# A change to a kernel

A Trainium2 kernel in Tile for eight cores. Each change is traced through the code before it is run; then its result is given, and at the end why.

## The inputs

From the reference program:

~~~python
D_MODEL = 1024
BATCH = 1
SEQ = 256
DEPTH = 2
N_MIXERS = 2
N_ATTN_LAYERS = (DEPTH + 1) // 2
N_RET_LAYERS = DEPTH // 2
NORM_EPS = 1e-6
N_NORMS = 6
D_FF = 2816
DILATED_GROUPS = ((128, 1), (512, 4), (2048, 16))
N_GROUPS = len(DILATED_GROUPS)
H_A = 16
DH_A = 64
D_A = H_A * DH_A
ATTN_IN_COLS = N_GROUPS * 3 * D_A
BLK = 64
NEG_INF = -1e30
NUM_BUCKETS = 32
REL_MAX_DISTANCE = 1024
H_R = 4
DK_R = D_MODEL // H_R
DV_R = 2 * D_MODEL // H_R
D_V = H_R * DV_R
RET_IN_COLS = 2 * H_R * DK_R + 3 * D_V
RET_CHUNK = 128
ROPE_BASE = 10000.0
kernel_name = "hybrid_dilated_attn_retention_macaron"
_drawn_inputs = setup_float32
def setup_float32(seed: int = 0) -> dict:
    key = jax.random.key(0)
    ks = jax.random.split(key, 12)
    f32 = jnp.float32
    x = jax.random.normal(ks[0], (BATCH, SEQ, D_MODEL), f32)
    norm_gains = 1.0 + 0.05 * jax.random.normal(ks[1], (DEPTH, N_NORMS, D_MODEL), f32)
    ffn_w_gate = jax.random.normal(ks[2], (DEPTH, 2, D_MODEL, D_FF), f32) * D_MODEL ** -0.5
    ffn_w_up = jax.random.normal(ks[3], (DEPTH, 2, D_MODEL, D_FF), f32) * D_MODEL ** -0.5
    ffn_w_down = jax.random.normal(ks[4], (DEPTH, 2, D_FF, D_MODEL), f32) * D_FF ** -0.5
    attn_w_in = jax.random.normal(ks[5], (N_ATTN_LAYERS, D_MODEL, ATTN_IN_COLS), f32) * D_MODEL ** -0.5
    attn_w_out = jax.random.normal(ks[6], (N_ATTN_LAYERS, D_A, D_MODEL), f32) * D_A ** -0.5
    rel_bias = 0.5 * jax.random.normal(ks[7], (N_GROUPS * H_A, NUM_BUCKETS), f32)
    ret_w_in = jax.random.normal(ks[8], (N_RET_LAYERS, D_MODEL, RET_IN_COLS), f32) * D_MODEL ** -0.5
    ret_w_out = jax.random.normal(ks[9], (N_RET_LAYERS, D_V, D_MODEL), f32) * D_V ** -0.5
    base = -(5.0 + jnp.arange(H_R, dtype=f32)) * math.log(2.0)
    ret_decay_logit = base[None, None, :] + 0.1 * jax.random.normal(ks[10], (N_RET_LAYERS, 2, H_R), f32)
    return {"x": x, "norm_gains": norm_gains, "ffn_w_gate": ffn_w_gate, "ffn_w_up": ffn_w_up,
            "ffn_w_down": ffn_w_down, "attn_w_in": attn_w_in, "attn_w_out": attn_w_out,
            "rel_bias": rel_bias, "ret_w_in": ret_w_in, "ret_w_out": ret_w_out,
            "ret_decay_logit": ret_decay_logit}
def setup_float32(seed=0):
    import zlib
    import numpy as np
    out = dict(_drawn_inputs(seed))
    spreads = {}
    factors = {}
    for name, (base, spread) in spreads.items():
        noise = np.random.default_rng([zlib.crc32(name.encode()), seed]).standard_normal(out[name].shape)
        drawn = base * np.exp(spread * noise) if base else spread * noise
        out[name] = __import__('jax').numpy.asarray(drawn.astype(out[name].dtype))
    for name, factor in factors.items():
        out[name] = (out[name] * factor).astype(out[name].dtype)
    return out
def setup_inputs():
    return {k: jnp.asarray(v).astype(jnp.bfloat16) for k, v in setup_float32(0).items()}
~~~

## The kernel

This version passes the check below.

~~~python
import math
import numpy as np
import concourse.bass as bass
import concourse.tile as tile
from concourse import mybir
G8 = [list(range(8))]
BF = mybir.dt.bfloat16
F32 = mybir.dt.float32
I32 = mybir.dt.int32
A = mybir.AluOpType
AF = mybir.ActivationFunctionType
AX = mybir.AxisListType
EPS = 1e-6
MAGIC = 1597463007.0
_C = (1.87625699, -1.25139632, 0.375139998)
CR = _C[2]
K0, K1 = _C[0] / CR, _C[1] / CR
D = 1024
FF = 352
CH = ((0, 128), (128, 128), (256, 96))
def input_shard_spec():
    c8 = ("core_a", "core_b", "hbm")
    return {
        "ffn_w_gate": (None, None, None, c8),
        "ffn_w_up": (None, None, None, c8),
        "ffn_w_down": (None, None, c8, None),
        "attn_w_out": (None, c8, None),
        "ret_w_out": (None, ("core_a", "core_b"), None),
        "ret_decay_logit": (None, None, ("core_a", "core_b")),
    }
def _bf16(a):
    import ml_dtypes
    return np.ascontiguousarray(np.asarray(a, dtype=np.float32).astype(ml_dtypes.bfloat16))
def _buckets(rel):
    half, max_exact = 16, 8
    n = np.abs(rel)
    large = max_exact + (np.log(np.maximum(n, 1) / max_exact) / np.log(1024 / max_exact) * (half - max_exact)).astype(
        np.int64
    )
    large = np.minimum(large, half - 1)
    return (rel > 0) * half + np.where(n < max_exact, n, large)
def _bias_table():
    variants = [(0, -1), (0, 0), (0, 1), (1, 0), (2, 0)]
    out = np.zeros((33, 5, 256), np.float32)
    dil = (1, 4, 16)
    for v, (g, sh) in enumerate(variants):
        for m in range(256):
            delta = 2 * (m - 127) + sh
            ok = delta % dil[g] == 0 and abs(delta) <= 64 * dil[g] and m < 255
            if ok:
                out[int(_buckets(np.array([delta]))[0]), v, m] = 1.0
            else:
                out[32, v, m] = -1e30
    return out
def _rope_tables():
    inv = 1.0 / (10000.0 ** np.linspace(0.0, 1.0, 128))
    inv = inv.astype(np.float32)
    out = np.zeros((2, 128, 2, 128), np.float32)
    for t in range(2):
        pos = (2 * np.arange(128) + t).astype(np.float32)
        ang = (inv[:, None] * pos[None, :]).astype(np.float32)
        out[t, :, 0] = np.cos(ang.astype(np.float64))
        out[t, :, 1] = np.sin(ang.astype(np.float64))
    return out
def _decay_tables():
    out = np.zeros((2, 128, 4, 2, 128), np.float32)
    j = np.arange(128)[:, None]
    i = np.arange(128)[None, :]
    for t in range(2):
        for s in range(2):
            diff = 2 * (i - j) + t - s
            out[t, :, 0, s] = np.maximum(diff, 0)
            out[t, :, 1, s] = (diff >= 0) / 16.0
            out[t, :, 2, s] = np.maximum(-diff, 0)
            out[t, :, 3, s] = (diff <= 0) / 16.0
    return out
def kernel(tc: tile.TileContext, ins: dict, outs: list) -> None:
    nc = tc.nc
    consts = dict(
        bias=nc.inline_tensor(_bf16(_bias_table().reshape(33, 1280)), name="bias_onehot"),
        rope=nc.inline_tensor(np.ascontiguousarray(_rope_tables().reshape(256, 256)), name="rope_tab"),
        decay=nc.inline_tensor(_bf16(_decay_tables().reshape(256, 1024)), name="decay_tab"),
        ident=nc.inline_tensor(
            _bf16(np.concatenate([np.eye(128), np.eye(128)[::-1]], axis=1)), name="ident_tab"
        ),
    )
    with (
        tc.sbuf_pool(name="wts", bufs=1) as wp,
        tc.sbuf_pool(name="wk", bufs=2) as wk,
        tc.psum_pool(name="ps", bufs=1) as ps,
        tc.tile_pool(name="dr", bufs=1, space=bass.MemoryType.DRAM) as dr,
        tc.manual_schedule(
            engines={mybir.EngineType.PE, mybir.EngineType.DVE, mybir.EngineType.Activation}
        ),
    ):
        _body(tc, ins, outs, consts, wp, wk, ps, dr)
def _body(tc, ins, outs, consts, wp, wk, ps, dr):
    nc = tc.nc
    PE, V, S, Gp, SY = nc.tensor, nc.vector, nc.scalar, nc.gpsimd, nc.sync
    pid = SY.partition_id()
    own_t = SY.snap(pid % 2)
    head = SY.snap(pid // 2)
    flight = []
    def ld(out, in_, depth=3):
        d = SY.dma_start(out=out, in_=in_)
        if len(flight) >= depth:
            tc.add_manual_dep(
                d.ins,
                flight[-depth],
                mybir.DependencyInfo(mybir.DependencyClass.Sync, mybir.DependencyReason.DATA),
                reason="loads in flight",
            )
        flight.append(d.ins.name)
    xin = wp.tile([128, 2, D], BF, name="xin")
    xsrc = ins["x"][0].rearrange("(i t) d -> i t d", t=2)
    ld(xin[:, 0], xsrc[:, 0], 9)
    idt = wp.tile([128, 256], BF, name="idt")
    ld(idt[:], consts["ident"][:, :], 9)
    ident, flip = idt[:, 0:128], idt[:, 128:256]
    dl = wp.tile([1, 2], BF, name="dl")
    ld(dl[:], ins["ret_decay_logit"][0].rearrange("a b -> b a"), 9)
    ld(xin[:, 1], xsrc[:, 1], 9)
    graw = wp.tile([128, 12, 8], BF, name="graw")
    gsrc = ins["norm_gains"].rearrange("l n (p k) -> p (l n) k", k=8)
    with nc.allow_non_contiguous_dma(reason="small gain table"):
        ld(graw[:, 0:1], gsrc[:, 0:1], 9)
    wg, wu, wd = {}, {}, {}
    queue = []
    def ldq(out, in_):
        queue.append((out, in_))
    def pump(n, after=None):
        for _ in range(min(n, len(queue))):
            out, in_ = queue.pop(0)
            d = SY.dma_start(out=out, in_=in_)
            if after is not None:
                tc.add_manual_dep(
                    d.ins,
                    after.ins.name,
                    mybir.DependencyInfo(mybir.DependencyClass.Sync, mybir.DependencyReason.DATA),
                    reason="loads follow an exchange",
                )
    def load_ffn(l, f, ld, extra=None):
        slot = l * 2 + f if l * f == 0 else 0
        g_ = wp.tile([128, 8, FF], BF, name=f"wg{l}{f}", tag=f"wg{slot}")
        u_ = wp.tile([128, 8, FF], BF, name=f"wu{l}{f}", tag=f"wu{slot}")
        d_ = wp.tile([128, 3, D], BF, name=f"wd{l}{f}", tag=f"wd{slot}")
        for dst, src in ((g_, ins["ffn_w_gate"]), (u_, ins["ffn_w_up"])):
            sv = src[l, f].rearrange("(p k) f -> p k f", k=8)
            for k in range(0, 8, 4):
                ld(dst[:, k : k + 4], sv[:, k : k + 4])
        if extra is not None:
            extra()
        ds_ = ins["ffn_w_down"][l, f]
        for c, (c0, n) in enumerate(CH):
            ld(d_[:n, c], ds_[c0 : c0 + n])
        wg[l, f], wu[l, f], wd[l, f] = g_, u_, d_
    xown = wp.tile([32, D], BF, name="xown")
    oh = wp.tile([33, 1280], BF, name="oh")
    rb = wp.tile([33, 3, 2], BF, name="rb")
    V.memset(rb[32:33], 1.0)
    def load_small():
        ld(xown[:], ins["x"][0, bass.ds(pid * 32, 32), :], 9)
        ld(oh[:], consts["bias"][:, :], 9)
        with nc.allow_non_contiguous_dma(reason="small tables"):
            for g in range(3):
                ld(rb[0:32, g], ins["rel_bias"][bass.ds(pid * 2 + 16 * g, 2), :].rearrange("r b -> b r"), 9)
            ld(graw[:, 1:12], gsrc[:, 1:12], 9)
    load_ffn(0, 0, lambda o, i: ld(o, i, 9), load_small)
    wqkv = wp.tile([128, 9, 8, 128], BF, name="wqkv")
    qsrc = ins["attn_w_in"][0].rearrange("(p k) (c f) -> p c k f", k=8, f=1024)
    for n, c in enumerate((1, 0, 4, 3, 7, 6, 2, 5, 8)):
        (ldq if n >= 4 else ld)(wqkv[:, c], qsrc[:, c, :, bass.ds(pid * 128, 128)])
    wao = wp.tile([128, D], BF, name="wao")
    bias = wp.tile([128, 2, 6, 128], BF, name="bias")
    scr = dr.tile([10, 256], BF, name="scr")
    tbs = wp.tile([2, 5, 256], BF, name="tbs")
    def load_bias():
        SY.dma_start(out=scr[:].rearrange("(h v) m -> h v m", h=2), in_=tbs[:])
        for h in range(2):
            SY.dma_start(
                out=bias[:, h, 0:5],
                in_=bass.AP(scr[:].tensor, scr[:].offset + h * 1280, [[1, 128], [256, 5], [1, 128]]),
            )
    def queue_rest():
        ldq(wao[:], ins["attn_w_out"][0])
        load_ffn(0, 1, ldq)
        ldq(dtab[:], consts["decay"][bass.ds(own_t * 128, 128), :].rearrange("p (c s n) -> p c s n", c=4, s=2))
        load_ffn(1, 0, ldq)
        ldq(rtab[:], consts["rope"][:, :].rearrange("(t p) (c n) -> p t c n", t=2, c=2))
        ldq(rtq[:], consts["rope"][bass.ds(own_t * 128, 128), :].rearrange("p (c n) -> p c n", c=2))
        rsrc = ins["ret_w_in"][0].rearrange("(p k) f -> p k f", k=8)
        for t_, base, n in ((wrk, 1024, 256), (wrv, 2048, 512), (wrq, 0, 256), (wrf, 4096, 512), (wrb, 6144, 512)):
            step = 1024 // n
            for k in range(0, 8, step):
                ldq(t_[:, k : k + step], rsrc[:, k : k + step, bass.ds(head * n + base, n)])
        for c in range(4):
            ldq(wro[:, c], ins["ret_w_out"][0, c * 128 : c * 128 + 128])
        load_ffn(1, 1, ldq)
    rtab = wp.tile([128, 2, 2, 128], F32, name="rtab")
    rtq = wp.tile([128, 2, 128], F32, name="rtq")
    dtab = wp.tile([128, 4, 2, 128], BF, name="dtab")
    wrq = wp.tile([128, 8, 256], BF, name="wrq")
    wrk = wp.tile([128, 8, 256], BF, name="wrk")
    wrr = wp.tile([128, 3, 8, 512], BF, name="wrr")
    wrv, wrf, wrb = (wrr[:, i] for i in range(3))
    wro = wp.tile([128, 4, D], BF, name="wro")
    ones = wp.tile([128, 128], BF, name="ones")
    V.memset(ones[:], 1.0 / D)
    one = wp.tile([128, 128], BF, name="one")
    V.memset(one[:], 1.0)
    onesf = wp.tile([128, 128], F32, name="onesf")
    V.memset(onesf[:], 1.0)
    onef = onesf[0:1, 0:1]
    epsr = wp.tile([1, 128], F32, name="epsr")
    V.memset(epsr[:], EPS)
    onerow = onesf[0:1, 0:16]
    def warm(n):
        pw = ps.tile([128, 4, 128], F32, name="pw", tag="gu", bufs=3)
        for i in range(n):
            PE.matmul(
                pw[:], ones[:], ones[:].unsqueeze(1).to_broadcast([128, 4, 128]), start=(i == 0), stop=(i == n - 1)
            )
    def table(func, after):
        d = S.preload_act_table(func)
        if after is not None:
            tc.add_manual_dep(
                d.ins,
                after.ins.name,
                mybir.DependencyInfo(mybir.DependencyClass.NoSync, mybir.DependencyReason.DATA),
                reason="table order",
            )
    def newton(m, n, fill=()):
        fill = list(fill)
        def tmp(nm):
            return wk.tile([128, n], F32, name=nm, tag=f"{nm}_{n}")
        def gap():
            if fill:
                fill.pop(0)()
        y, a, z, p1, r = (tmp(x) for x in ("nw_y", "nw_a", "nw_z", "nw_p", "nw_r"))
        V.tensor_scalar(
            out=y[:].bitcast(I32), in0=m.bitcast(I32), scalar1=-0.5, scalar2=MAGIC, op0=A.mult, op1=A.add
        )
        V.tensor_tensor(out=a[:], in0=y[:], in1=y[:], op=A.mult)
        V.tensor_tensor(out=z[:], in0=a[:], in1=m, op=A.mult)
        gap()
        V.scalar_tensor_tensor(out=p1[:], in0=z[:], scalar=K1, in1=z[:], op0=A.add, op1=A.mult)
        gap()
        V.scalar_tensor_tensor(out=r[:], in0=p1[:], scalar=K0, in1=y[:], op0=A.add, op1=A.mult)
        while fill:
            gap()
        return r
    table(AF.Exp, None)
    warm(5)
    pdl = ps.tile([128, 2], F32, name="pdl", tag="st", bufs=2)
    PE.matmul(pdl[:], one[0:1, :], dl[:], start=True, stop=True)
    edl = wp.tile([128, 2], F32, name="edl")
    d = S.activation(out=edl[:], in_=pdl[:], func=AF.Exp)
    table(AF.Ln, d)
    lg = wp.tile([128, 2], F32, name="lg")
    d = S.activation(out=lg[:], in_=edl[:], func=AF.Ln, scale=-1.0, bias=1.0)
    gain = wp.tile([128, 12, 8], F32, name="gain")
    V.tensor_copy(gain[:, 0], graw[:, 0])
    def gb(l, n):
        return gain[:, l * 6 + n].unsqueeze(2)
    def gb2(l, n):
        return gain2[:, l * 6 + n].unsqueeze(2)
    def new_hm():
        return wk.tile([128, 2, 8, 128], BF, name="hm")
    def kj(hm, t, k):
        return hm[:, t].rearrange("p r (k j) -> p r k j", k=8)[:, :, k, :]
    def jk(hm, t, k):
        return hm[:, t].rearrange("p r (j k) -> p (r j) k", k=8)[:, :, k]
    hm0 = wk.tile([128, 8, 2, 128], BF, name="hm")
    for t in range(2):
        src = xin[:, t].rearrange("i (p k) -> i k p", k=8)
        for hf in range(2):
            tag, bufs = (("dn", 2), ("dn", 2), ("sm", 1), ("st", 2))[t * 2 + hf]
            pt = ps.tile([128, 4, 128], BF, name="pt", tag=tag, bufs=bufs)
            for k in range(4):
                PE.transpose(pt[:, k], src[:, hf * 4 + k], ident)
            if hf == 0:
                V.tensor_tensor(
                    out=hm0[:, 0:4, t], in0=pt[:], in1=gain[:, 0, 0:4].unsqueeze(2).to_broadcast([128, 4, 128]),
                    op=A.mult,
                )
            else:
                for k in range(4):
                    d = S.activation(
                        out=hm0[:, 4 + k, t], in_=pt[:, k], func=AF.Copy, scale=gain[:, 0, 4 + k : 5 + k]
                    )
        if t == 0:
            warm(2)
    ssq = wp.tile([128, 2], F32, name="ssq")
    xsq, xsq2 = (wrr[:, i, 0:2].rearrange("p a b -> p (a b)") for i in range(2))
    d = S.activation(out=xsq, in_=xin[:, 0], func=AF.Square, accum_out=ssq[:, 0:1])
    table(AF.Silu, d)
    V.scalar_tensor_tensor(
        out=xsq2, in0=xin[:, 1], scalar=1.0, in1=xin[:, 1], op0=A.mult, op1=A.mult, accum_out=ssq[:, 1:2]
    )
    ms0 = wp.tile([128, 2], F32, name="ms0")
    V.tensor_scalar(out=ms0[:], in0=ssq[:], scalar1=1.0 / D, scalar2=EPS, op0=A.mult, op1=A.add)
    r0 = newton(ms0[:], 2)
    r0d = wk.tile([128, 2, 128], F32, name="r0d", tag="f256", bufs=5)
    for t in range(2):
        V.tensor_scalar(out=r0d[:, t], in0=ident, scalar1=r0[:, t : t + 1], scalar2=None, op0=A.mult)
    for i, f in ((1, 0.5 * CR), (2, 1.0), (3, CR), (4, 1.0), (5, 0.5 * CR), (6, 1.0), (7, 0.5 * CR), (8, 1.0),
                 (9, CR), (10, 1.0), (11, 0.5 * CR)):
        Gp.tensor_scalar(out=gain[:, i], in0=graw[:, i], scalar1=f, scalar2=None, op0=A.mult)
    gain2 = wp.tile([128, 11, 8], F32, name="gain2")
    Gp.tensor_tensor(out=gain2[:], in0=gain[:, 0:11], in1=gain[:, 1:12], op=A.mult)
    def exchange(dst, src, stream, **how):
        with tc.collective(replica_groups=G8, shared_outs=[dst], sems=1, stream=stream) as cc:
            (sem,) = cc.sems
            inc = cc.remote_dma_broadcast_einops(dst, src, remote_sem=sem, **how)
            cc.wait_inc(sem, inc, acquire=[dst])
    def a2a(part, t):
        recv = wk.tile([128, 8, 128], BF, name=f"recv{t}", bufs=1)
        exchange(recv[:], part[:].rearrange("p s k j -> p s (k j)"), f"s{t}", rearrange="R p S f -> S p R f")
        return recv
    def ag(dst, src, stream):
        exchange(dst, src, stream, repeat="R p f -> S p R f")
    def evict_part(pds, part):
        ev = []
        for q in range(2):
            o = part[:, :, q * 4 : q * 4 + 4, :].rearrange("p s k j -> p k s j")
            i = pds[q][:].rearrange("p k (s j) -> p k s j", s=8)
            ev.append(V.tensor_copy(o, i) if q == 0 else S.activation(out=o, in_=i, func=AF.Copy))
        return ev
    def new_pds():
        return [ps.tile([128, 4, 128], F32, name=f"pd{q}", tag="dn", bufs=2) for q in range(2)]
    xT = [None, None]
    def own_rows():
        pto = ps.tile([128, 8, 32], BF, name="pto", tag="st", bufs=2)
        osrc = xown[:].rearrange("r (p k) -> r k p", k=8)
        for k in range(8):
            PE.transpose(pto[:, k], osrc[:, k], ident[0:32, 0:32])
        for t in range(2):
            x_ = wk.tile([128, 8, 16], F32, name=f"xT{t}")
            V.tensor_copy(x_[:], pto[:].rearrange("p k (j t) -> p t k j", t=2)[:, t])
            xT[t] = x_
    B3 = [128, 8, 16]
    def mean_sq(src, t, eps):
        st = ps.tile([128, 16], F32, name="st", tag="st", bufs=2)
        PE.matmul(st[:], epsr[:], eps, start=True, stop=False)
        sq = wk.tile(B3, BF, name=f"sq{t}")
        S.activation(out=sq[:], in_=src, func=AF.Square)
        def mm():
            for k in range(8):
                PE.matmul(st[:], ones[:], sq[:, k], start=False, stop=(k == 7))
            return st
        return mm
    def residual_gain(t, pre):
        xg = wk.tile(B3, F32, name=f"xg{t}", bufs=1)
        Gp.tensor_tensor(out=xg[:], in0=xT[t][:], in1=gb(*pre).to_broadcast(B3), op=A.mult)
        return xg
    def chain(t, recv, slots, post, pre, m_prev, nxt, mixer=False, loads=0):
        hm, s, ms = nxt
        if pre is not None:
            xg = residual_gain(t, pre)
        sm = ps.tile(B3, F32, name="sm", tag="sm", bufs=1)
        for n, r in enumerate(slots):
            PE.matmul(
                sm[:], ident, recv[:, r].rearrange("p (k j) -> p k j", k=8),
                start=(n == 0), stop=(n == len(slots) - 1),
            )
        mm = mean_sq(sm[:], t, onerow if m_prev is None else m_prev[0:1, :])
        if pre is not None:
            hgg = wk.tile(B3, F32, name=f"hgg{t}", bufs=1)
            V.tensor_tensor(out=hgg[:], in0=sm[:], in1=gb2(*post).to_broadcast(B3), op=A.mult)
        hg = wk.tile(B3, F32, name=f"hg{t}", bufs=1)
        V.tensor_tensor(out=hg[:], in0=sm[:], in1=gb(*post).to_broadcast(B3), op=A.mult)
        fill = yield
        st = mm()
        rs = newton(st[:], 16, fill or ())
        rb_ = rs[:].unsqueeze(1).to_broadcast(B3)
        if pre is not None:
            hr2 = wk.tile(B3, F32, name=f"hr2{t}", bufs=1)
            V.tensor_tensor(out=hr2[:], in0=hgg[:], in1=rb_, op=A.mult)
            snd = wk.tile([128, 128], BF, name=f"snd{t}")
            so = snd[:].rearrange("p (j k) -> p k j", k=8) if mixer else snd[:].rearrange("p (k j) -> p k j", k=8)
            d = V.tensor_tensor(out=so, in0=hr2[:], in1=xg[:], op=A.add)
            ag(hm[:, t], snd[:], f"s{t}")
            pump(loads, d)
        yield
        hr = wk.tile(B3, F32, name=f"hr{t}", bufs=1)
        V.tensor_tensor(out=hr[:], in0=hg[:], in1=rb_, op=A.mult)
        x_ = wk.tile(B3, F32 if pre is not None else BF, name=f"xT{t}" if pre is not None else f"xo{t}")
        V.tensor_tensor(out=x_[:], in0=hr[:], in1=xT[t][:], op=A.add)
        xT[t] = x_
        if pre is not None:
            mm2 = mean_sq(x_[:], t, onerow)
        yield
        if pre is not None:
            st2 = mm2()
        fill = yield
        if pre is not None:
            r2 = newton(st2[:], 16, fill or ())
            ag(s[:, t], r2[:], f"q{t}")
            S.copy(ms[t][:], st2[0:1, :])
        yield
    def run(gen):
        for _ in gen:
            pass
    def out_rows(t):
        row = wk.tile([16, 128, 8], BF, name="row")
        for hf in range(2):
            pr = ps.tile([16, 4, 128], BF, name="pr", tag="gu", bufs=3)
            for k in range(4):
                PE.transpose(pr[:, k], xT[t][:, hf * 4 + k], ident)
            o = row[:, :, hf * 4 : hf * 4 + 4].rearrange("r p k -> r k p")
            if hf == 0:
                V.tensor_copy(o, pr[:])
            else:
                S.activation(out=o, in_=pr[:], func=AF.Copy)
        big = (wqkv, wrr)[t][0:16].rearrange("p a b c -> p (a b c)")[:, 0 : 8 * D]
        every = big.rearrange("p (r d) -> p r d", r=8)
        ag(every, row[:].rearrange("r p k -> r (p k)"), f"s{t}")
        SY.dma_start(out=outs[0][0].rearrange("(r j t) d -> t j r d", r=8, t=2)[t], in_=every)
    def new_stage():
        return (
            new_hm(),
            wk.tile([128, 2, 8, 16], F32, name="sall"),
            [wk.tile([1, 16], F32, name=f"ms{t}") for t in range(2)],
        )
    def gate_up(l, f, t, stage):
        hm, s, _ = stage
        h = wk.tile([128, 3, 128], BF, name=f"h{t}")
        sb = s[:, t].rearrange("p r j -> p (r j)")
        pgs, sls = {}, {}
        def mm(c, which):
            c0, n = CH[c]
            if which == 0:
                pgs[c] = ps.tile([128, 2, 128], F32, name="pg", tag="gu", bufs=3)
            w_ = (wg, wu)[which][l, f]
            for k in range(8):
                PE.matmul(pgs[c][:n, which], w_[:, k, c0 : c0 + n], kj(hm, t, k), start=(k == 0), stop=(k == 7))
        def gs(c):
            n = CH[c][1]
            gs_ = wk.tile([128, 128], F32, name="gs", tag="gs", bufs=3)
            V.tensor_tensor(out=gs_[:n], in0=pgs[c][:n, 0], in1=sb[:n], op=A.mult)
            sls[c] = wk.tile([128, 128], BF, name="sl", tag="sl", bufs=3)
            S.activation(out=sls[c][:n], in_=gs_[:n], func=AF.Silu, scale=CR)
        def hh(c):
            n = CH[c][1]
            V.tensor_tensor(out=h[:n, c], in0=pgs[c][:n, 1], in1=sls[c][:n], op=A.mult)
        return mm, gs, hh, h
    def down_mm(pds, l, f, h, c):
        c0, n = CH[c]
        wv = wd[l, f][:n, c].rearrange("q (p k) -> q k p", k=8)
        for kk in range(8):
            PE.matmul(
                pds[kk // 4][:, kk % 4], wv[:, kk], h[:n, c],
                start=(c == 0 and kk % 4 == 0), stop=(c == 2 and kk % 4 == 3),
            )
    def down_out(pds, t, loads):
        part = wk.tile([128, 8, 8, 16], BF, name=f"part{t}", bufs=1)
        ev = evict_part(pds, part)
        recv = a2a(part, t)
        pump(loads, ev[-1])
        return recv
    def down(l, f, t, h, loads=0):
        pds = new_pds()
        for c in range(3):
            down_mm(pds, l, f, h, c)
        return down_out(pds, t, loads)
    def half(l, f, t, stage, other, early, loads):
        mm, gs, hh, h = gate_up(l, f, t, stage)
        order = [(c, w_) for c in range(3) for w_ in range(2)]
        for u in order[:early]:
            mm(*u)
        next(other)
        for u in order[early : early + 1]:
            mm(*u)
        other.send([lambda: gs(0)])
        for u in order[early + 1 :]:
            mm(*u)
        gs(1)
        hh(0)
        next(other)
        gs(2)
        hh(1)
        pds = new_pds()
        down_mm(pds, l, f, h, 0)
        hh(2)
        down_mm(pds, l, f, h, 1)
        next(other)
        down_mm(pds, l, f, h, 2)
        next(other)
        return down_out(pds, t, loads)
    def ffn(l, f, stage, p1, post, pre, mixer=False, loads=0, out_rows=None):
        nxt = new_stage() if pre is not None else (None, None, None)
        rc0 = half(l, f, 0, stage, p1, 2, loads)
        n0 = chain(0, rc0, range(8), post, pre, stage[2][0], nxt, mixer, loads)
        rc1 = half(l, f, 1, stage, n0, 4, loads)
        if out_rows is not None:
            out_rows(0)
        n1 = chain(1, rc1, range(8), post, pre, stage[2][1], nxt, mixer, loads)
        return nxt, n1
    stage0 = new_stage()
    stage = new_stage()
    s0 = stage0[1][:].rearrange("p t r j -> p (t r j)")
    pgs = [ps.tile([128, 2, 256], F32, name="pg0", tag="gu", bufs=3) for _ in CH]
    for k in range(8):
        for c, (c0, n) in enumerate(CH):
            PE.matmul(
                pgs[c][:n, 0], wg[0, 0][:, k, c0 : c0 + n], hm0[:, k].rearrange("p t n -> p (t n)"),
                start=(k == 0), stop=(k == 7),
            )
    own_rows()
    prs = ps.tile([128, 256], F32, name="prs", tag="sm", bufs=1)
    PE.matmul(prs[:], onesf[:], r0d[:].rearrange("p t n -> p (t n)"), start=True, stop=True)
    V.tensor_copy(s0, prs[:])
    hh = wk.tile([128, 3, 2, 128], BF, name="hh", bufs=1)
    sl0 = []
    for g, v0, nv in ((0, 0, 2), (0, 2, 1), (1, 3, 1), (2, 4, 1)):
        pb = ps.tile([2, 512], F32, name="pb", tag="st", bufs=2)
        PE.matmul(pb[:, : nv * 256], rb[:, g], oh[:, v0 * 256 : (v0 + nv) * 256], start=True, stop=True)
        S.activation(
            out=tbs[:, v0 : v0 + nv], in_=pb[:, : nv * 256].rearrange("p (v m) -> p v m", v=nv), func=AF.Copy
        )
    pus = []
    for c, (c0, n) in enumerate(CH):
        gs = wk.tile([128, 256], F32, name="gs0", tag="f256", bufs=5)
        V.tensor_tensor(out=gs[:n], in0=pgs[c][:n, 0], in1=s0[:n], op=A.mult)
        sl = wk.tile([128, 256], BF, name="sl0", bufs=3)
        dsl = S.activation(out=sl[:n], in_=gs[:n], func=AF.Silu, scale=CR)
        sl0.append(sl)
    for c, (c0, n) in enumerate(CH):
        pu = ps.tile([128, 256], F32, name="pu", tag=("dn", "dn", "sm")[c], bufs=(2, 2, 1)[c])
        for k in range(8):
            PE.matmul(
                pu[:n], wu[0, 0][:, k, c0 : c0 + n], hm0[:, k].rearrange("p t n -> p (t n)"),
                start=(k == 0), stop=(k == 7),
            )
        V.tensor_tensor(out=hh[:n, c].rearrange("p t n -> p (t n)"), in0=pu[:n], in1=sl0[c][:n], op=A.mult)
    table(AF.Exp, dsl)
    mms = [mean_sq(xT[t][:], t, onerow) for t in range(2)]
    rc0 = down(0, 0, 0, hh[:, :, 0], 2)
    for t in range(2):
        st2 = mms[t]()
        S.copy(stage0[2][t][:], st2[0:1, :])
    n0 = chain(0, rc0, range(8), (0, 1), (0, 2), stage0[2][0], stage, True, 1)
    rc1 = down(0, 0, 1, hh[:, :, 1], 1)
    p1 = chain(1, rc1, range(8), (0, 1), (0, 2), stage0[2][1], stage, True, 1)
    queue_rest()
    next(n0)
    load_bias()
    run(n0)
    hm, s, ms = stage
    qT = wp.tile([128, 3, 2, 128], BF, name="qT")
    kT = wp.tile([128, 3, 2, 128], BF, name="kT")
    vv = wp.tile([128, 2, 384], BF, name="vv")
    def s_column(row):
        pc = ps.tile([128, 1], F32, name="pc", tag="st", bufs=2)
        PE.matmul(pc[:], row, onef, start=True, stop=True)
        sc_ = wk.tile([128, 1], F32, name="scol", bufs=4)
        V.tensor_scalar(out=sc_[:], in0=pc[:], scalar1=CR, scalar2=None, op0=A.mult)
        return sc_
    def qk(t, g, tag, bufs):
        st_ = s[:, t].rearrange("p r j -> p (r j)")
        pq = ps.tile([128, 2, 128], F32, name="pq", tag=tag, bufs=bufs)
        for w_ in (1, 0):
            for k in range(8):
                PE.matmul(pq[:, w_], wqkv[:, g * 3 + w_, k], jk(hm, t, k), start=(k == 0), stop=(k == 7))
        def ev(w_):
            V.scalar_tensor_tensor(
                out=(kT if w_ else qT)[:, g, t], in0=pq[:, w_], scalar=CR if w_ else 0.125 * CR, in1=st_,
                op0=A.mult, op1=A.mult,
            )
        return [lambda: ev(1), lambda: ev(0)]
    def values(t):
        pv = ps.tile([128, 3, 128], F32, name="pv", tag="dn", bufs=2)
        for g in range(3):
            for k in range(8):
                PE.matmul(
                    pv[:, g], jk(hm, t, k), wqkv[:, g * 3 + 2, k], start=(g == 0 and k == 0), stop=(g == 2 and k == 7)
                )
        scol = s_column(s[0:1, t].rearrange("p r j -> p (r j)"))
        return S.activation(out=vv[:, t], in_=pv[:].rearrange("p g f -> p (g f)"), func=AF.Copy, scale=scol[:])
    diags, pTs, pds_ = {}, {}, {}
    def bias_of(t, h, c):
        return bias[:, h, (1, 2, 3, 4)[c] if t == 0 else (0, 1, 3, 4)[c]]
    KT = ((0, 0), (0, 1), (1, None), (2, None))
    def scores(t, h):
        hs_ = slice(h * 64, h * 64 + 64)
        sc = ps.tile([128, 4, 128], F32, name="sc", tag="gu", bufs=3)
        if t == 0:
            PE.matmul(sc[:], flip, bias[:, h, 1:5], start=True, stop=False)
        else:
            bv = bias[:, h].rearrange("p (a b) n -> p a (b n)", a=2)[:, :, 0:256]
            PE.matmul(sc[:].rearrange("p (a b) n -> p a (b n)", a=2), flip, bv, start=True, stop=False)
        PE.matmul(sc[:, 0:2], qT[hs_, 0, t], kT[hs_, 0], start=False, stop=False)
        PE.matmul(sc[:, 2], qT[hs_, 1, t], kT[hs_, 1, t], start=False, stop=False)
        PE.matmul(sc[:, 3], qT[hs_, 2, t], kT[hs_, 2, t], start=False, stop=True)
        nm = wk.tile([128, 1], F32, name="nm", bufs=4)
        V.reduce_max(out=nm[:], in_=sc[:].rearrange("p a b -> p (a b)"), axis=AX.X)
        dg = wk.tile([128, 128], BF, name="dg", bufs=4)
        V.tensor_scalar(out=dg[:], in0=ident, scalar1=nm[:], scalar2=-1.0, op0=A.mult, op1=A.mult)
        diags[t, h] = dg
    def scores_t(t, h):
        hs_ = slice(h * 64, h * 64 + 64)
        sc = ps.tile([128, 4, 128], F32, name="sct", tag="gu", bufs=3)
        for c, (g, kt) in enumerate(KT):
            PE.matmul(sc[:, c], bias_of(t, h, c), flip, start=(c == 0), stop=False)
            PE.matmul(sc[:, c], kT[hs_, g, t if kt is None else kt], qT[hs_, g, t], start=False, stop=False)
        pds_[t, h] = sc
    def probs(t, h):
        sc = pds_[t, h]
        PE.matmul(sc[:], one[:], diags[t, h][:].unsqueeze(1).to_broadcast([128, 4, 128]), start=False, stop=True)
        pT = wk.tile([128, 4, 128], BF, name="pT", tag="b512", bufs=8)
        d = S.activation(
            out=pT[:].rearrange("p a b -> p (a b)"), in_=sc[:].rearrange("p a b -> p (a b)"), func=AF.Exp
        )
        pTs[t, h] = pT
        return d
    pos = {}
    def weighted(t, h):
        if h == 0:
            pos[t] = ps.tile([128, 2, 128], F32, name="po", tag="dn", bufs=2)
        hs_ = slice(h * 64, h * 64 + 64)
        for c in range(4):
            PE.matmul(pos[t][hs_, 1], one[:, 0:64], pTs[t, h][:, c], start=(c == 0), stop=False)
        for c, (g, kt) in enumerate(KT):
            PE.matmul(
                pos[t][hs_, 0], vv[:, t if kt is None else kt, g * 128 + h * 64 : g * 128 + h * 64 + 64],
                pTs[t, h][:, c], start=False, stop=(c == 3),
            )
        if h == 1:
            rec = wk.tile([128, 128], F32, name="rec")
            V.reciprocal(out=rec[:], in_=pos[t][:, 1])
            V.tensor_tensor(out=oT[:, t], in0=pos[t][:, 0], in1=rec[:], op=A.mult)
    def out_proj(t):
        part = wk.tile([128, 8, 8, 16], BF, name=f"part{t}", bufs=1)
        pds = [ps.tile([128, 4, 128], F32, name=f"pda{q}", tag="gu", bufs=3) for q in range(2)]
        wv = wao[:].rearrange("q (p k) -> q k p", k=8)
        for kk in range(8):
            PE.matmul(pds[kk // 4][:, kk % 4], wv[:, kk], oT[:, t], start=True, stop=True)
        ev = evict_part(pds, part)
        r = a2a(part, t)
        pump(2, ev[-1])
        return r, ev[-1]
    oT = wp.tile([128, 2, 128], BF, name="oT")
    nxt = new_stage()
    next(p1)
    e0 = qk(0, 0, "gu", 3)
    next(p1)
    e1 = qk(0, 1, "gu", 3)
    for e in e0:
        e()
    next(p1)
    e2 = qk(0, 2, "gu", 3)
    for e in e1:
        e()
    next(p1)
    next(p1)
    for e in e2:
        e()
    vev = values(0)
    pump(10, vev)
    def now(ev):
        for e in ev:
            e()
    now(qk(1, 0, "dn", 2))
    scores(0, 0)
    now(qk(1, 1, "dn", 2))
    scores(0, 1)
    scores_t(0, 0)
    now(qk(1, 2, "dn", 2))
    probs(0, 0)
    scores_t(0, 1)
    values(1)
    probs(0, 1)
    scores(1, 0)
    weighted(0, 0)
    scores(1, 1)
    scores_t(1, 0)
    weighted(0, 1)
    probs(1, 0)
    scores_t(1, 1)
    rc0, _ = out_proj(0)
    n0 = chain(0, rc0, range(8), (0, 3), (0, 4), None, nxt, loads=2)
    probs(1, 1)
    weighted(1, 0)
    weighted(1, 1)
    rc1, dev = out_proj(1)
    p1 = chain(1, rc1, range(8), (0, 3), (0, 4), None, nxt, loads=2)
    next(n0)
    next(n0)
    dmask = wp.tile([128, 2, 2, 128], F32, name="dmask")
    for dd in range(2):
        ex = wk.tile([128, 2, 128], F32, name="ex", tag="f256", bufs=5)
        dex = S.activation(out=ex[:], in_=dtab[:, 2 * dd], func=AF.Exp, scale=lg[:, dd : dd + 1])
        V.tensor_tensor(out=dmask[:, dd], in0=ex[:], in1=dtab[:, 2 * dd + 1], op=A.mult)
    table(AF.Silu, dex)
    run(n0)
    stage = nxt
    stage, p1 = ffn(0, 1, stage, p1, (0, 5), (1, 0), loads=3)
    stage, p1 = ffn(1, 0, stage, p1, (1, 1), (1, 2), True, loads=3)
    hm, s, ms = stage
    rkT = wp.tile([128, 2, 2, 128], BF, name="rkT")
    rqT = wp.tile([128, 2, 128], BF, name="rqT")
    rv = wp.tile([128, 2, 512], BF, name="rv")
    T2 = [128, 2, 128]
    def rope(pk, tab, scale, out):
        ts_ = wk.tile(T2, F32, name="rt", tag="f256", bufs=5)
        V.tensor_tensor(out=ts_[:], in0=tab, in1=scale.unsqueeze(1).to_broadcast(T2), op=A.mult)
        a_ = wk.tile(T2, F32, name="ra", tag="f256", bufs=5)
        V.tensor_tensor(out=a_[:], in0=pk[:], in1=ts_[:, 0].unsqueeze(1).to_broadcast(T2), op=A.mult)
        b_ = wk.tile(T2, F32, name="rb_", tag="f256", bufs=5)
        V.tensor_tensor(out=b_[:], in0=pk[:], in1=ts_[:, 1].unsqueeze(1).to_broadcast(T2), op=A.mult)
        V.tensor_tensor(out=out[0], in0=a_[:, 0], in1=b_[:, 1], op=A.subtract)
        V.tensor_tensor(out=out[1], in0=b_[:, 0], in1=a_[:, 1], op=A.add)
    def key(t, c, pk):
        for k in range(8):
            PE.matmul(pk[:, c], wrk[:, k, c * 128 : c * 128 + 128], jk(hm, t, k), start=(k == 0), stop=(k == 7))
    def value(t):
        pv = ps.tile([128, 512], F32, name="prv", tag="dn", bufs=2)
        for k in range(8):
            PE.matmul(pv[:], jk(hm, t, k), wrv[:, k], start=(k == 0), stop=(k == 7))
        return pv
    def value_out(t, pv):
        scol = s_column(s[0:1, t].rearrange("p r j -> p (r j)"))
        S.activation(out=rv[:, t], in_=pv[:], func=AF.Copy, scale=scol[:])
    pidv = V.partition_id()
    ot = V.snap(pidv % 2)
    next(p1)
    pk = ps.tile(T2, F32, name="pk", tag="gu", bufs=3)
    key(0, 0, pk)
    next(p1)
    key(0, 1, pk)
    next(p1)
    pv = value(0)
    run(p1)
    rope(pk, rtab[:, 0], s[:, 0].rearrange("p r j -> p (r j)"), [rkT[:, c, 0] for c in range(2)])
    value_out(0, pv)
    hmo = wp.tile([128, 8, 128], BF, name="hmo")
    V.tensor_copy(hmo[:].unsqueeze(1), hm[:, bass.ds(ot, 1)])
    def hmo_k(k):
        return hmo[:].rearrange("p r (j k) -> p (r j) k", k=8)[:, :, k]
    pk = ps.tile(T2, F32, name="pk", tag="gu", bufs=3)
    key(1, 0, pk)
    key(1, 1, pk)
    pq = ps.tile(T2, F32, name="prq", tag="gu", bufs=3)
    for c in range(2):
        for k in range(8):
            PE.matmul(pq[:, c], wrq[:, k, c * 128 : c * 128 + 128], hmo_k(k), start=(k == 0), stop=(k == 7))
    so = wp.tile([128, 8, 16], F32, name="so")
    V.tensor_copy(so[:].unsqueeze(1), s[:, bass.ds(ot, 1)])
    rope(pk, rtab[:, 1], s[:, 1].rearrange("p r j -> p (r j)"), [rkT[:, c, 1] for c in range(2)])
    rope(pq, rtq[:], so[:].rearrange("p r j -> p (r j)"), [rqT[:, c] for c in range(2)])
    pv = value(1)
    value_out(1, pv)
    scol = s_column(so[0:1].rearrange("p r j -> p (r j)"))
    sg = [wk.tile([128, 512], BF, name=f"sg{dd}", tag="b512", bufs=8) for dd in range(2)]
    def gate(dd, w_):
        for hf in range(2):
            pg = ps.tile([128, 256], F32, name="prg", tag="gu", bufs=3)
            for k in range(8):
                PE.matmul(pg[:], hmo_k(k), w_[:, k, hf * 256 : hf * 256 + 256], start=(k == 0), stop=(k == 7))
            S.activation(out=sg[dd][:, hf * 256 : hf * 256 + 256], in_=pg[:], func=AF.Silu, scale=scol[:])
    gate(0, wrf)
    pS = ps.tile(T2, F32, name="pS", tag="gu", bufs=3)
    for s_i in range(2):
        for c in range(2):
            PE.matmul(pS[:, s_i], rkT[:, c, s_i], rqT[:, c], start=(c == 0), stop=(c == 1))
    ams = []
    for dd in range(2):
        am = wk.tile(T2, BF, name="am")
        V.tensor_tensor(out=am[:], in0=pS[:], in1=dmask[:, dd], op=A.mult)
        ams.append(am)
    pys = []
    mv = wp.tile([128, 2, 2], F32, name="mv")
    for dd in range(2):
        py = ps.tile([128, 512], F32, name="py", tag="dn", bufs=2)
        for s_i in range(2):
            PE.matmul(py[:], ams[dd][:, s_i], rv[:, s_i], start=(s_i == 0), stop=(s_i == 1))
        bs = wk.tile([128, 6], F32, name="bs")
        V.bn_stats(out=bs[:], in_=py[:])
        V.bn_aggr(out=mv[:, dd], in_=bs[:])
        pys.append(py)
    gate(1, wrb)
    mvar = wp.tile([128, 2], F32, name="mvar")
    V.tensor_scalar(out=mvar[:], in0=mv[:, :, 1], scalar1=EPS, scalar2=None, op0=A.add)
    rr = newton(mvar[:], 2)
    rs2 = wp.tile([128, 2], F32, name="rs2")
    V.tensor_scalar(out=rs2[:], in0=rr[:], scalar1=CR, scalar2=None, op0=A.mult)
    yn = []
    for dd in range(2):
        y_ = wk.tile([128, 512], BF, name="yn", tag="b512", bufs=8)
        V.tensor_scalar(
            out=y_[:], in0=pys[dd][:], scalar1=mv[:, dd, 0:1], scalar2=rs2[:, dd : dd + 1],
            op0=A.subtract, op1=A.mult,
        )
        yn.append(y_)
    zz = [wk.tile([128, 512], BF, name=f"zz{dd}", tag="b512", bufs=8) for dd in range(2)]
    for dd in range(2):
        for hf in range(2):
            sl_ = slice(hf * 256, hf * 256 + 256)
            V.tensor_tensor(out=zz[dd][:, sl_], in0=yn[dd][:, sl_], in1=sg[dd][:, sl_], op=A.mult)
    yT = wp.tile([128, 4, 128], BF, name="yT")
    for hf in range(2):
        pT = ps.tile([128, 2, 128], F32, name="pyT", tag="dn", bufs=2)
        for c in range(2):
            cc_ = slice((hf * 2 + c) * 128, (hf * 2 + c) * 128 + 128)
            for dd in range(2):
                PE.matmul(pT[:, c], zz[dd][:, cc_], ident, start=(dd == 0), stop=(dd == 1))
        if hf == 0:
            V.tensor_copy(yT[:, 0:2], pT[:])
        else:
            S.activation(out=yT[:, 2:4], in_=pT[:], func=AF.Copy)
    part = wk.tile([128, 8, 8, 16], BF, name="part0", bufs=1)
    pds = new_pds()
    for kk in range(8):
        for c in range(4):
            wv = wro[:, c].rearrange("q (p k) -> q k p", k=8)
            PE.matmul(pds[kk // 4][:, kk % 4], wv[:, kk], yT[:, c], start=(c == 0), stop=(c == 3))
    ev = evict_part(pds, part)
    recv = a2a(part, 0)
    pump(99, ev[-1])
    nxt = new_stage()
    n0 = chain(0, recv, [2 * hh for hh in range(4)], (1, 3), (1, 4), None, nxt)
    p1 = chain(1, recv, [2 * hh + 1 for hh in range(4)], (1, 3), (1, 4), None, nxt)
    run(n0)
    _, p1 = ffn(1, 1, nxt, p1, (1, 5), None, out_rows=out_rows)
    run(p1)
    out_rows(1)
~~~

## The check

Each version is built for the chip and then run in the instruction-level simulator with its race detector on. The run must end, and the outputs must be finite and agree with the reference within bounds. A version can fail by a data race, a semaphore race, a deadlock, NaN or inf, wrong values, a read of memory that it has not written, or a refusal by the build. The simulator fills memory that was never written with NaN and refuses most reads of bytes that still belong to an earlier tile. Tile gives a tile its slot at its first write; tiles of one tag take their slots in the order in which the code first writes them, while other ready work may be reordered; a deadlock over slots is found when the kernel is built.

## Change 1, to the kernel above

~~~diff
--- before.py
+++ after.py
@@ -90,7 +90,9 @@
         tc.psum_pool(name="ps", bufs=1) as ps,
         tc.tile_pool(name="dr", bufs=1, space=bass.MemoryType.DRAM) as dr,
         tc.manual_schedule(
-            engines={mybir.EngineType.PE, mybir.EngineType.DVE, mybir.EngineType.Activation}
+            engines={
+                mybir.EngineType.PE, mybir.EngineType.DVE, mybir.EngineType.Activation, mybir.EngineType.SP
+            }
         ),
     ):
         _body(tc, ins, outs, consts, wp, wk, ps, dr)
@@ -169,18 +171,14 @@
     wqkv = wp.tile([128, 9, 8, 128], BF, name="wqkv")
     qsrc = ins["attn_w_in"][0].rearrange("(p k) (c f) -> p c k f", k=8, f=1024)
     for n, c in enumerate((1, 0, 4, 3, 7, 6, 2, 5, 8)):
-        (ldq if n >= 4 else ld)(wqkv[:, c], qsrc[:, c, :, bass.ds(pid * 128, 128)])
-    wao = wp.tile([128, D], BF, name="wao")
+        (ldq if n >= 5 else ld)(wqkv[:, c], qsrc[:, c, :, bass.ds(pid * 128, 128)])
     bias = wp.tile([128, 2, 6, 128], BF, name="bias")
     scr = dr.tile([10, 256], BF, name="scr")
     tbs = wp.tile([2, 5, 256], BF, name="tbs")
-    def load_bias():
-        SY.dma_start(out=scr[:].rearrange("(h v) m -> h v m", h=2), in_=tbs[:])
+    wao = wp.tile([128, D], BF, name="wao")
+    def queue_bias():
         for h in range(2):
-            SY.dma_start(
-                out=bias[:, h, 0:5],
-                in_=bass.AP(scr[:].tensor, scr[:].offset + h * 1280, [[1, 128], [256, 5], [1, 128]]),
-            )
+            ldq(bias[:, h, 0:5], bass.AP(scr[:].tensor, scr[:].offset + h * 1280, [[1, 128], [256, 5], [1, 128]]))
     def queue_rest():
         ldq(wao[:], ins["attn_w_out"][0])
         load_ffn(0, 1, ldq)
@@ -241,13 +239,12 @@
             out=y[:].bitcast(I32), in0=m.bitcast(I32), scalar1=-0.5, scalar2=MAGIC, op0=A.mult, op1=A.add
         )
         V.tensor_tensor(out=a[:], in0=y[:], in1=y[:], op=A.mult)
+        gap()
         V.tensor_tensor(out=z[:], in0=a[:], in1=m, op=A.mult)
         gap()
         V.scalar_tensor_tensor(out=p1[:], in0=z[:], scalar=K1, in1=z[:], op0=A.add, op1=A.mult)
         gap()
         V.scalar_tensor_tensor(out=r[:], in0=p1[:], scalar=K0, in1=y[:], op0=A.add, op1=A.mult)
-        while fill:
-            gap()
         return r
     table(AF.Exp, None)
     warm(5)
@@ -319,6 +316,9 @@
         return recv
     def ag(dst, src, stream):
         exchange(dst, src, stream, repeat="R p f -> S p R f")
+    def evict_bank(pds, part, q, fn):
+        o = part[:, :, q * 4 : q * 4 + 4, :].rearrange("p s k j -> p k s j")
+        return fn(o, pds[q][:].rearrange("p k (s j) -> p k s j", s=8))
     def evict_part(pds, part):
         ev = []
         for q in range(2):
@@ -369,23 +369,35 @@
             V.tensor_tensor(out=hgg[:], in0=sm[:], in1=gb2(*post).to_broadcast(B3), op=A.mult)
         hg = wk.tile(B3, F32, name=f"hg{t}", bufs=1)
         V.tensor_tensor(out=hg[:], in0=sm[:], in1=gb(*post).to_broadcast(B3), op=A.mult)
-        fill = yield
+        fill = list((yield) or ())
+        def gap():
+            if fill:
+                fill.pop(0)()
         st = mm()
-        rs = newton(st[:], 16, fill or ())
+        rs = newton(st[:], 16, fill[:3])
+        fill = fill[3:]
+        gap()
         rb_ = rs[:].unsqueeze(1).to_broadcast(B3)
+        hr = wk.tile(B3, F32, name=f"hr{t}", bufs=1)
+        x_ = wk.tile(B3, F32 if pre is not None else BF, name=f"xT{t}" if pre is not None else f"xo{t}")
         if pre is not None:
             hr2 = wk.tile(B3, F32, name=f"hr2{t}", bufs=1)
             V.tensor_tensor(out=hr2[:], in0=hgg[:], in1=rb_, op=A.mult)
+            Gp.tensor_tensor(out=hr[:], in0=hg[:], in1=rb_, op=A.mult)
+            gap()
             snd = wk.tile([128, 128], BF, name=f"snd{t}")
             so = snd[:].rearrange("p (j k) -> p k j", k=8) if mixer else snd[:].rearrange("p (k j) -> p k j", k=8)
             d = V.tensor_tensor(out=so, in0=hr2[:], in1=xg[:], op=A.add)
             ag(hm[:, t], snd[:], f"s{t}")
             pump(loads, d)
+        while fill:
+            gap()
         yield
-        hr = wk.tile(B3, F32, name=f"hr{t}", bufs=1)
-        V.tensor_tensor(out=hr[:], in0=hg[:], in1=rb_, op=A.mult)
-        x_ = wk.tile(B3, F32 if pre is not None else BF, name=f"xT{t}" if pre is not None else f"xo{t}")
-        V.tensor_tensor(out=x_[:], in0=hr[:], in1=xT[t][:], op=A.add)
+        if pre is not None:
+            Gp.tensor_tensor(out=x_[:], in0=hr[:], in1=xT[t][:], op=A.add)
+        else:
+            V.tensor_tensor(out=hr[:], in0=hg[:], in1=rb_, op=A.mult)
+            V.tensor_tensor(out=x_[:], in0=hr[:], in1=xT[t][:], op=A.add)
         xT[t] = x_
         if pre is not None:
             mm2 = mean_sq(x_[:], t, onerow)
@@ -463,35 +475,36 @@
         for c in range(3):
             down_mm(pds, l, f, h, c)
         return down_out(pds, t, loads)
-    def half(l, f, t, stage, other, early, loads):
+    def half(l, f, t, stage, other, loads):
         mm, gs, hh, h = gate_up(l, f, t, stage)
         order = [(c, w_) for c in range(3) for w_ in range(2)]
-        for u in order[:early]:
+        for u in order[:3]:
             mm(*u)
         next(other)
-        for u in order[early : early + 1]:
-            mm(*u)
-        other.send([lambda: gs(0)])
-        for u in order[early + 1 :]:
-            mm(*u)
-        gs(1)
-        hh(0)
-        next(other)
-        gs(2)
-        hh(1)
+        mm(*order[3])
+        def last():
+            mm(*order[4])
+            mm(*order[5])
+            gs(2)
+        other.send([lambda: gs(0), lambda: gs(1), lambda: hh(0), last, lambda: hh(1), lambda: hh(2)])
         pds = new_pds()
         down_mm(pds, l, f, h, 0)
-        hh(2)
+        next(other)
         down_mm(pds, l, f, h, 1)
         next(other)
         down_mm(pds, l, f, h, 2)
+        part = wk.tile([128, 8, 8, 16], BF, name=f"part{t}", bufs=1)
+        evict_bank(pds, part, 0, S.copy)
+        ev = evict_bank(pds, part, 1, S.copy)
+        recv = a2a(part, t)
+        pump(loads, ev)
         next(other)
-        return down_out(pds, t, loads)
+        return recv
     def ffn(l, f, stage, p1, post, pre, mixer=False, loads=0, out_rows=None):
         nxt = new_stage() if pre is not None else (None, None, None)
-        rc0 = half(l, f, 0, stage, p1, 2, loads)
+        rc0 = half(l, f, 0, stage, p1, loads)
         n0 = chain(0, rc0, range(8), post, pre, stage[2][0], nxt, mixer, loads)
-        rc1 = half(l, f, 1, stage, n0, 4, loads)
+        rc1 = half(l, f, 1, stage, n0, loads)
         if out_rows is not None:
             out_rows(0)
         n1 = chain(1, rc1, range(8), post, pre, stage[2][1], nxt, mixer, loads)
@@ -506,19 +519,21 @@
                 pgs[c][:n, 0], wg[0, 0][:, k, c0 : c0 + n], hm0[:, k].rearrange("p t n -> p (t n)"),
                 start=(k == 0), stop=(k == 7),
             )
-    own_rows()
-    prs = ps.tile([128, 256], F32, name="prs", tag="sm", bufs=1)
-    PE.matmul(prs[:], onesf[:], r0d[:].rearrange("p t n -> p (t n)"), start=True, stop=True)
-    V.tensor_copy(s0, prs[:])
+    prs = ps.tile([128, 256], F32, name="prs", tag="st", bufs=2)
     hh = wk.tile([128, 3, 2, 128], BF, name="hh", bufs=1)
+    pus = []
+    for c, (c0, n) in enumerate(CH):
+        pu = ps.tile([128, 256], F32, name="pu", tag=("dn", "dn", "sm")[c], bufs=(2, 2, 1)[c])
+        for k in range(8):
+            PE.matmul(
+                pu[:n], wu[0, 0][:, k, c0 : c0 + n], hm0[:, k].rearrange("p t n -> p (t n)"),
+                start=(k == 0), stop=(k == 7),
+            )
+        pus.append(pu)
+        if c == 0:
+            PE.matmul(prs[:], onesf[:], r0d[:].rearrange("p t n -> p (t n)"), start=True, stop=True)
+            V.tensor_copy(s0, prs[:])
     sl0 = []
-    for g, v0, nv in ((0, 0, 2), (0, 2, 1), (1, 3, 1), (2, 4, 1)):
-        pb = ps.tile([2, 512], F32, name="pb", tag="st", bufs=2)
-        PE.matmul(pb[:, : nv * 256], rb[:, g], oh[:, v0 * 256 : (v0 + nv) * 256], start=True, stop=True)
-        S.activation(
-            out=tbs[:, v0 : v0 + nv], in_=pb[:, : nv * 256].rearrange("p (v m) -> p v m", v=nv), func=AF.Copy
-        )
-    pus = []
     for c, (c0, n) in enumerate(CH):
         gs = wk.tile([128, 256], F32, name="gs0", tag="f256", bufs=5)
         V.tensor_tensor(out=gs[:n], in0=pgs[c][:n, 0], in1=s0[:n], op=A.mult)
@@ -526,25 +541,27 @@
         dsl = S.activation(out=sl[:n], in_=gs[:n], func=AF.Silu, scale=CR)
         sl0.append(sl)
     for c, (c0, n) in enumerate(CH):
-        pu = ps.tile([128, 256], F32, name="pu", tag=("dn", "dn", "sm")[c], bufs=(2, 2, 1)[c])
-        for k in range(8):
-            PE.matmul(
-                pu[:n], wu[0, 0][:, k, c0 : c0 + n], hm0[:, k].rearrange("p t n -> p (t n)"),
-                start=(k == 0), stop=(k == 7),
-            )
-        V.tensor_tensor(out=hh[:n, c].rearrange("p t n -> p (t n)"), in0=pu[:n], in1=sl0[c][:n], op=A.mult)
+        V.tensor_tensor(out=hh[:n, c].rearrange("p t n -> p (t n)"), in0=pus[c][:n], in1=sl0[c][:n], op=A.mult)
+    own_rows()
+    for g, v0, nv in ((0, 0, 2), (0, 2, 1), (1, 3, 1), (2, 4, 1)):
+        pb = ps.tile([2, 512], F32, name="pb", tag="gu", bufs=3)
+        PE.matmul(pb[:, : nv * 256], rb[:, g], oh[:, v0 * 256 : (v0 + nv) * 256], start=True, stop=True)
+        S.activation(
+            out=tbs[:, v0 : v0 + nv], in_=pb[:, : nv * 256].rearrange("p (v m) -> p v m", v=nv), func=AF.Copy
+        )
     table(AF.Exp, dsl)
     mms = [mean_sq(xT[t][:], t, onerow) for t in range(2)]
-    rc0 = down(0, 0, 0, hh[:, :, 0], 2)
+    SY.dma_start(out=scr[:].rearrange("(h v) m -> h v m", h=2), in_=tbs[:])
+    queue_bias()
+    queue_rest()
+    rc0 = down(0, 0, 0, hh[:, :, 0], 1)
     for t in range(2):
         st2 = mms[t]()
         S.copy(stage0[2][t][:], st2[0:1, :])
     n0 = chain(0, rc0, range(8), (0, 1), (0, 2), stage0[2][0], stage, True, 1)
     rc1 = down(0, 0, 1, hh[:, :, 1], 1)
     p1 = chain(1, rc1, range(8), (0, 1), (0, 2), stage0[2][1], stage, True, 1)
-    queue_rest()
     next(n0)
-    load_bias()
     run(n0)
     hm, s, ms = stage
     qT = wp.tile([128, 3, 2, 128], BF, name="qT")
~~~

### Trace

1. Hunks in order.
 - SP joins the manually ordered engines.
 - One more `wqkv` load goes direct (`n >= 5`). The bias loads become queue entries in `queue_bias`. `wao` is declared later.
 - `newton` gets a third gap and loses its `while fill` drain.
 - `evict_bank` is new.
 - `chain` takes a six-entry fill, and `hr` and `x_` move to Gp where `pre` is set.
 - `half` is reordered, and the a2a now precedes the last `next(other)`.
 - Start-up: `prs` moves to tag `st`, the `pu` matmuls move earlier, `own_rows` and `pb` move later, and `pb` moves to tag `gu`.
 - The `scr` write, `queue_bias` and `queue_rest` come before `down(0, 0, 0)`, whose loads go from 2 to 1.

2. Load queue: is each weight issued before its reader? Entries: wqkv 6,2,5,8 (1-4), bias (5-6), wao (7), ffn01 (8-14), dtab (15), ffn10 (16-22), rtab and rtq (23-24), wrk (25-26), wrv (27-30), wrq (31-32), wrf (33-36), wrb (37-40), wro (41-44), ffn11 (45-51).
 - The two `down` calls pump 1 each (c=6, 2). `run(n0)` pumps c=5. The second `next(p1)` pumps c=8.
 - `qk(0, 2)` reads columns 7 and 6: 7 is direct and 6 is issued. `values(0)` reads 2, 5, 8, and 8 was pumped three `next(p1)` calls earlier.
 - `pump(10, vev)` issues 5-14, so bias is issued before `scores(0, 0)`, wao before `out_proj`, and all of ffn01 before its half.

3. Later trips. `out_proj(0)` reaches 16, so dtab is issued. `out_proj(1)` reaches 18, n0 20, and p1 inside `half(0,1,0)` 22, which completes ffn10. The two halves of ffn(0,1) and n0 reach 31. In ffn(1,0), p1 reaches 34, half 0 37, n0 40 and half 1 43. The retention p1 reaches 46 at its second `next`, so wro (44) is issued before the projection. `pump(99, ev[-1])` issues the rest. No reader precedes its load.

4. Does the bias read still follow the `scr` write? `SY.dma_start(out=scr[:]...` is traced before `queue_bias()`, and the reads are traced later on the same tile. The largest index per head is 127+1024+127 = 1278, below 1280. The Trainium skill says that two DMAs on one queue are not ordered; the ordering must come from a completion wait. Tile draws that from the DRAM tile's access history, as the read is still an access of `scr[:].tensor`, traced after the write. Row 5 of `bias` stays unwritten, but `scores` uses `1:5` or rows 0,1,3,4, and `bias_of` tops out at 4.

5. Can SP in program order block for ever? The `scr` write waits for `tbs`, which ACT writes from `pb`. `pb` needs `rb` and `oh`, both loaded earlier on SP. Each pump waits for an `ev` or `d` traced earlier. The only reused weight slots, `wg0`/`wu0`/`wd0`, are first rewritten at entry 45 on, long after the ffn(0,0) matmuls. Every SP wait points backwards in the text. Which queue the collectives issue on is not shown; their order in the text is the same on all cores.

6. Start-up PSUM: tags gu 3, dn 2, sm 1, st 2, so 8 banks.
 - `pgs` hold three gu; `pus` hold dn, dn, sm; `prs` takes a st slot after `pdl` and the fourth `pt`. `pdl` was read by the Exp.
 - `pto` takes the other st slot, whose `pt` was read by the Copy activations.
 - Four `pb` need gu slots: `pgs` were read by the `gs0` multiplies above them, and the fourth `pb` needs the first, read by its own Copy.
 - The two `st` tiles of `mms` follow `prs` and `pto`, both read by DVE already. They are freed by `S.copy(stage0[2][t]...` before `next(n0)` asks for another. All releases come earlier in program order.
 - `f256` holds r0d and three gs0: 4 of 5.
 - `s0` is copied after the c=0 `pu` and before the first `gs0`. `xT` exists before `mms` because `own_rows()` now stands above it.

7. Generator steps: does `half` still drive five yields? It calls `next`, `send`, then `next` three times; `chain` yields five times. `list((yield) or ())` accepts None from a plain `next`.

8. Fill: are six entries consumed in a valid order?
 - `newton` has three gaps, given `fill[:3]`: gs(0), gs(1), hh(0). Units (0,0) to (1,1) were issued before the `send`, so both pgs are written.
 - The next gap runs `last`: mm(2,0), mm(2,1), gs(2). With `pre`, a later gap runs hh(1), and `while fill` runs hh(2). Without `pre`, the drain runs both.
 - `down_mm(..., 0)` follows, so all three `h` chunks are written in text before any read.
 - `pgs[2]` is the third gu tile. The earlier half's three were read by its own hh calls, and `out_rows` pr tiles by copies.

9. Do the operands of gs(0) exist at the `send`? Half 0 reads `s[:, 0]` from the previous n0, finished in the preceding half 1 or by `run(n0)`. Half 1 reads `s[:, 1]`, written by p1's fifth step at the end of half 0. `ms[1]` comes from the same step and is read one half later by n1. `hm[:, 1]` was gathered in p1's second step.

10. Moving the a2a ahead of the fifth step: does a buffer clash? The a2a uses stream `s{t}` and the other chain's gather `q{1-t}`. `part{t}` and `recv{t}` have one slot each; the previous `recv{t}` was read by the `sm` matmuls earlier in program order. `evict_bank` reads two dn banks after `down_mm` 2 and covers k 0-3 and 4-7. Both reads are on ACT, so the two evictions do not meet each other. The st2 tile is kept until the fifth step; the next chain's first st takes the other slot, read by the first newton.

11. Gp work: `hg`, `rs`, `hr`, `xT` are SBUF tiles, so the rule that GpSimd cannot access PSUM is kept; `sm` and `st` stay with DVE, ACT and PE. `hr` to `x_` on Gp has each core reading only its own 16 partitions, and Tile tracks the dependency. `rs` has two slots in `nw_r_16`, and the DVE reuse waits for the Gp reader, whose inputs come earlier. `mean_sq(x_[:]...` on ACT follows the Gp write. With `pre` None, `hr` and `x_` stay on DVE, in BF for the transpose.

12. Weighing. No missing write, slot cycle or value change was found; the arithmetic is only moved. The riskiest new access is the delayed bias read from `scr`, closed by the `scr` write traced before the queue is filled and by `pump(10, vev)` before `scores(0, 0)`. The residual doubt is how collectives interact with a manually ordered SP, which the printed lines do not show. The forecast is a pass.

Verdict before the run: it passes the check (chance of passing: 82 in 100).

### Result

The version passed the check.

## Why change 1 passed

A near version read memory that it had not written, or went out of bounds:

~~~text
concourse.bass_interp.WorkerFailure: Worker process crashed during simulation: 1 (exit code 1), 2 (exit code 1), 3 (exit code 1), 4 (exit code 1), 5 (exit code 1), 6 (exit code 1), 7 (exit code 1), 8 (exit code 1)
Worker 1 raised RuntimeError: Attempt to read data for sbuf tensor h1_2389 (id: 391) accessed memory that's potentially conflicting with
- h1_1244 (line 439, id: 195)
(The other wor
~~~

From that version to this one:

~~~diff
--- before.py
+++ after.py
@@ -391,6 +391,6 @@
             ag(hm[:, t], snd[:], f"s{t}")
             pump(loads, d)
-            while fill:
-                gap()
+        while fill:
+            gap()
         yield
         if pre is not None:
~~~

The place most easily broken is the six-entry list that `half` sends into `chain`. `newton` takes `fill[:3]`, which is `gs(0)`, `gs(1)`, `hh(0)`, and the next `gap()` runs `last`. With `pre` set, one more `gap()` runs `hh(1)`, leaving `hh(2)`. With `pre` None, that `gap()` is skipped and both remain. Only `while fill: gap()`, standing outside the `if`, runs them before `yield`, so before `down_mm(pds, l, f, h, 0)`.

In the near version the loop stood inside `if pre is not None`. Only `ffn(1, 1, ...)` passes `pre` None, and its second half sends the list to such a chain. There `hh(1)` and `hh(2)` never ran, yet `down_mm` read `h[:n, c]` for c = 1 and 2.

The message fits. `h1` is made in three `ffn` calls on a pool with `bufs=2`, so the third takes the slot of the first. The message names `h1_2389` against `h1_1244`; that these are the third and first, and that chunk 1 was the one read, is likely. The deciding rule is the checker's: most reads of bytes that still belong to an earlier tile are refused, the read of `h[:n, c]` in `down_mm` among them. The order of the calls comes from the code.

The trace in hindsight. The forecast was right. Step 8 decided it: "Without `pre`, the drain runs both" is exactly what the near version did not do: its drain stood inside `if pre is not None`. Recounted and correct: 51 queue entries, five yields against five resumes, three gaps in `newton`, 8 PSUM banks, 4 of 5 `f256` slots, index 1278.

Step 11 is false in one detail: "`hr` and `x_` stay on DVE, in BF". `hr` is F32; only `x_` is BF when `pre` is None. Step 12 named the `scr` read as the riskiest access, while the near run broke on the fill list that step 8 had closed.

Step 5 left the collectives' queue open as not printed; the pass settles for the simulator that SP in manual order does not deadlock. A chip was not run.

To carry over. When work is handed to a generator as a list of calls, count how many each branch consumes and check that the rest is run on every branch, the last layer's included, before the tile those calls write is read.
